# A change to a kernel

A Trainium2 kernel in raw Bass for eight cores. Each change is traced through the code before it is run; then its result is given, and at the end why.

## The inputs

From the reference program:

~~~python
D_MODEL = 1024
BATCH = 8
SEQ = 2048
DEPTH = 2
DEC_BATCH = 128
DEC_SEQ = 8
PAST_LEN = 16384
PAGE_SIZE = 128
LRU_WIDTH = 3 * D_MODEL // 2
LRU_BLOCKS = 8
LRU_BLOCK = LRU_WIDTH // LRU_BLOCKS
LRU_CONV = 4
LRU_C = 8.0
GLA_HEADS = 4
GLA_DK = D_MODEL // (2 * GLA_HEADS)
GLA_DV = D_MODEL // GLA_HEADS
GLA_RANK = 16
GLA_TAU = 16.0
GLA_CHUNK = 64
D_FF = ((8 * D_MODEL // 3 + 127) // 128) * 128
FFN_CONV = 3
NORM_EPS = 1e-6
IN_SIZES = (LRU_WIDTH, LRU_WIDTH, GLA_HEADS * GLA_DK, GLA_HEADS * GLA_DK, GLA_HEADS * GLA_DV,
            GLA_HEADS * GLA_DV, GLA_RANK, D_MODEL, D_MODEL)
N_IN = sum(IN_SIZES)
kernel_name = "hybrid_rglru_gla_convffn_adaln_step"
def setup_inputs(seed: int = 0) -> dict:
    key = jax.random.key(seed)
    ks = iter(jax.random.split(key, 40))
    f32 = jnp.float32
    def nrm(shape, scale=1.0):
        return jax.random.normal(next(ks), shape, f32) * scale
    D = D_MODEL
    a0 = jax.random.uniform(next(ks), (DEPTH, LRU_WIDTH), f32, 0.9, 0.999)
    s = a0 ** (1.0 / LRU_C)
    lam = jnp.log(s) - jnp.log1p(-s)
    return {
        'x_prompt': nrm((BATCH, SEQ, D)),
        'x_sample': nrm((DEC_BATCH, DEC_SEQ, D)),
        'c_prompt': nrm((BATCH, D)),
        'c_sample': nrm((DEC_BATCH, D)),
        'state_lru_h': nrm((DEPTH, DEC_BATCH, LRU_WIDTH)),
        'state_lru_conv': nrm((DEPTH, DEC_BATCH, LRU_CONV - 1, LRU_WIDTH)),
        'state_gla': nrm((DEPTH, DEC_BATCH, GLA_HEADS, GLA_DK, GLA_DV)),
        'state_ffn_conv': nrm((DEPTH, DEC_BATCH, FFN_CONV - 1, D_FF)),
        'ada_w': nrm((DEPTH, D, 6 * D), 0.3 * D ** -0.5),
        'ada_b': nrm((DEPTH, 6 * D), 0.01),
        'norm_mix_g': 1.0 + nrm((DEPTH, D), 0.02),
        'norm_ffn_g': 1.0 + nrm((DEPTH, D), 0.02),
        'w_in': nrm((DEPTH, D, N_IN), D ** -0.5),
        'lru_conv_w': nrm((DEPTH, LRU_CONV, LRU_WIDTH), LRU_CONV ** -0.5),
        'lru_conv_b': nrm((DEPTH, LRU_WIDTH), 0.01),
        'lru_wa': nrm((DEPTH, LRU_BLOCKS, LRU_BLOCK, LRU_BLOCK), LRU_BLOCK ** -0.5),
        'lru_ba': nrm((DEPTH, LRU_WIDTH), 0.01),
        'lru_wx': nrm((DEPTH, LRU_BLOCKS, LRU_BLOCK, LRU_BLOCK), LRU_BLOCK ** -0.5),
        'lru_bx': nrm((DEPTH, LRU_WIDTH), 0.01),
        'lru_lambda': lam,
        'gla_w_lr': nrm((DEPTH, GLA_RANK, GLA_HEADS * GLA_DK), GLA_RANK ** -0.5),
        'gla_b_lr': nrm((DEPTH, GLA_HEADS * GLA_DK), 0.01),
        'gla_norm_g': 1.0 + nrm((DEPTH, GLA_DV), 0.02),
        'w_branch_a': nrm((DEPTH, LRU_WIDTH, D), LRU_WIDTH ** -0.5),
        'w_branch_b': nrm((DEPTH, GLA_HEADS * GLA_DV, D), (GLA_HEADS * GLA_DV) ** -0.5),
        'w_out': nrm((DEPTH, D, D), D ** -0.5),
        'ffn_w_up': nrm((DEPTH, D, 2 * D_FF), D ** -0.5),
        'ffn_conv_w': nrm((DEPTH, FFN_CONV, D_FF), FFN_CONV ** -0.5),
        'ffn_conv_b': nrm((DEPTH, D_FF), 0.01),
        'ffn_w_down': nrm((DEPTH, D_FF, D), D_FF ** -0.5),
        'final_norm_g': 1.0 + nrm((D,), 0.02),
    }
~~~

## The kernel

This version passes the check below. Parts that the changes do not touch are left out, as marked.

~~~python
import numpy as np
from contextlib import ExitStack
import concourse.bass as bass
import concourse.mybir as mybir
from concourse.bass_utils import run_bass_kernel_spmd
F32 = mybir.dt.float32
BF16 = mybir.dt.bfloat16
AF = mybir.ActivationFunctionType
ALU = mybir.AluOpType
MUL, ADD = ALU.mult, ALU.add
NCORES = 8
D = 1024
# ... lines 13 to 22 left out
NMAX = 768
WMAX = 384
BLOCKS = [[(0, 384, 384, 0), (384, 384, 384, 0)],
          [(0, 384, 384, 0), (384, 384, 384, 0)],
          [(0, 256, 256, 0), (256, 384, 256, 128)]]
GN = [768, 768, 640]
NSQ = 2
# ... lines 30 to 47 left out
    def up(self, *key):
        assert key not in self.now, key
        self.n += self.step
        self.now[key] = self.n
        return self.sem, self.step
    def mark(self, *key):
        self.now[key] = self.n
    def at(self, *key):
        if self.book.final:
            return self.sem, self.known[key]
        return self.sem, self.step
class Ring:
    def __init__(self, tiles):
        self.tiles, self.i, self.free, self.place, self.was = tiles, 0, [None] * len(tiles), {}, {}
    def give(self, key, sig, *done):
        self.give_at(self.i % len(self.tiles), key, sig, *done)
        self.i += 1
    def give_at(self, i, key, sig, *done):
        assert key not in self.place, key
        self.place[key] = i
        self.was[key] = self.free[i]
        self.free[i] = (sig, done)
    def of(self, *key):
        return self.tiles[self.place[key]]
    def before(self, *key):
        was = self.was[key]
        return was and was[0].at(*was[1])
class Banks:
    RANGES = {"X": (0, 1, 2), "L": (3, 4), "G": (5, 6, 7), "H": (3, 5, 6, 7), "all": range(8), "out": range(6), "dn": range(4)}
    def __init__(self, tiles):
        self.tiles, self.free, self.place, self.i = tiles, [None] * len(tiles), {}, {}
    def take(self, name, key, sig, *done):
        nums = self.RANGES[name]
        i = self.i.get(name, 0)
        self.i[name] = i + 1
        return self.take_bank(nums[i % len(nums)], key, sig, *done)
    def take_bank(self, i, key, sig, *done):
        was, self.free[i] = self.free[i], (sig, done)
        self.place[key] = i
        return self.tiles[i], was and was[0].at(*was[1])
    def of(self, *key):
        return self.tiles[self.place[key]]
def wait_if(e, was):
    if was:
        e.wait_ge(*was)
# ... lines 93 to 98 left out
def slab_k(t, kc, ncols):
    return t[:, 0:kc * ncols].rearrange("p (k n) -> p k n", n=ncols)
# ... lines 101 to 106 left out
def program(book):
# ... lines 108 to 116 left out
    dada = din("ada_t", (2, 24, 128, 2048))
    dwqv = din("w_qv", (2, 6, 128, 4096))
# ... lines 119 to 140 left out
    with ExitStack() as ctx:
        def sb(name, shape, dt=F32):
            return ctx.enter_context(nc.sbuf_tensor(name, list(shape), dt))
        def sig(name, step=1):
            return Sig(book, ctx, nc, name, step)
# ... lines 146 to 149 left out
        hT = sb("hT", (128, 8, NMAX + 4), BF16)
        U = sb("U", (128, 28 * NMAX), BF16)
        yAT = [U[:, 0:12 * n].rearrange("p (c n) -> p c n", n=n) for n in GN]
        yBT = [U[:, 12 * n:20 * n].rearrange("p (c n) -> p c n", n=n) for n in GN]
# ... lines 154 to 158 left out
        GF = sb("GF", (128, 16 * WMAX), BF16)
        gf_t = [GF[:, i * 2 * WMAX:(i + 1) * 2 * WMAX].bitcast(F32) for i in range(8)]
        xb_t = [sb("xb%d" % i, (128, WMAX), BF16)[:, :] for i in range(6)]
        kes_t = [sb("kes%d" % i, (128, 512), BF16)[:, :] for i in range(2)]
        atm_t = [sb("atm%d" % i, (128, 512), BF16)[:, :] for i in range(2)]
        ONB = sb("ONB", (128, 3 * 1024), BF16)
# ... lines 165 to 170 stand in the diff
        kee = sb("kee", (128, 512), BF16)
        km_t = [sb("km%d" % i, (128, 512), BF16)[:, :] for i in range(2)]
        s0f_t = [GF[:, i * 1024:(i + 1) * 1024].bitcast(F32).rearrange("p (s v) -> p s v", v=256) for i in range(4)]
        qdm_t = [GF[:, 4096 + i * 512:4608 + i * 512].rearrange("p (s t) -> p s t", t=32) for i in range(2)]
        os_t = [GF[:, 5120 + i * 512:5632 + i * 512].bitcast(F32) for i in range(2)] + \
# ... lines 176 to 182 left out
        scT = sb("scT", (128, 8, 17), BF16)
# ... lines 184 to 215 left out
        banks = Banks([ctx.enter_context(nc.psum_tensor("ps%d" % i, [128, 512], F32))[:, :] for i in range(8)])
        konst = sig("konst")
        in_vec, in_c, in_lri, in_wlr = sig("in_vec", 16), sig("in_c", 16), sig("in_lri", 16), sig("in_wlr", 16)
        in_x = [sig("in_x%d" % k, 16) for k in range(8)]
        re_x = [sig("re_x%d" % k, 16) for k in range(8)]
        st_x, st_y = sig("st_x", 16), sig("st_y", 16)
# ... lines 222 to 227 stand in the diff
        set_act, set_dve = sig("set_act"), sig("set_dve")
        mod_pe, mod_dve = sig("mod_pe"), sig("mod_dve")
        nrm_pe, nrm_act, nrm_dve, halo = sig("nrm_pe"), sig("nrm_act"), sig("nrm_dve"), sig("halo")
        gla_pe, gla_act, gla_dve, gla_pool = sig("gla_pe"), sig("gla_act"), sig("gla_dve"), sig("gla_pool")
        lru_pe, lru_act, lru_dve, lru_pool = sig("lru_pe"), sig("lru_act"), sig("lru_dve"), sig("lru_pool")
        mrg_pe, mrg_act, mrg_dve = sig("mrg_pe"), sig("mrg_act"), sig("mrg_dve")
        prj_pe, prj_dve = sig("prj_pe"), sig("prj_dve")
        ffn_pe, ffn_act, ffn_dve = sig("ffn_pe"), sig("ffn_act"), sig("ffn_dve")
        def smp(g):
            return GROUPS[g][2]
        def ntile(g):
            return GROUPS[g][1] + (1 if smp(g) else 0)
        def unit(u):
# ... lines 241 to 248 stand in the diff
            return TA[g].get(u + 1, [])
        def merge_order():
            return [(0, 0), (1, 0), (0, 1), (1, 1)] + [(m, b) for m in range(2, 8) for b in range(2)]
        def heads_s(g, u):
            return SH.get(u, []) if smp(g) else []
# ... lines 254 to 257 left out
            return [(mo, b) for mo in range(5) for b in range(2)] + [(mo, b) for b in range(2) for mo in range(5, 8)]
        def next_norm(l, g):
# ... lines 260 to 265 stand in the diff
        s0fs = Ring([(s0f_t[i], s0_in[i], s0_out[i]) for i in range(4)])
        s0bs = Ring(s0b_t)
        Ts, Ms, Is, Gs, XCs = Ring(l_t[0:4]), Ring(l_t[4:8]), Ring(l_t[8:12]), Ring(l_t[12:16] + l_t[22:23]), Ring(l_t[16:22])
        xps = Ring([l_t[23][:, 0:192], l_t[23][:, 192:384]])
        def place_norm(l, g, which, order=None):
            for (k, b) in order or [(k, b) for b in range(2) for k in range(8)]:
                xbs.give(("sq", l, g, which, b, k), nrm_pe, l, g, which, b, k)
            if which < 2:
                for b in range(2):
                    for k in range(8):
                        gfs.give(("t", l, g, which, b, k), nrm_act, l, g, which, "h", b, k)
                    if BLOCKS[g][b][3]:
                        for k in range(8):
                            gfs.give(("ts", l, g, which, k), nrm_dve, l, g, which, "hs", k)
        def place_slabs(l, g):
            s = 2 * g + l
            order = [2, 1, 0, 3, 4] if s % 2 else [0, 1, 2, 3, 4]
            def put(where, key, sg, *done):
# ... lines 284 to 290 stand in the diff
            put("D", "gl0", lru_pe, "i", 1, 2)
# ... lines 292 to 320 stand in the diff
            place_slabs(l, g)
            for b in range(2):
                for h in range(4):
                    gfs.give(("e1", l, g, b, h), gla_dve, l, g, "cum", b, h)
# ... lines 325 to 342 left out
            for u in range(8):
                for ci in range(3):
                    XCs.give((l, g, u, ci), lru_dve, l, g, "yA", u, ci)
                    xbs.give(("xcb", l, g, u, ci), lru_pe, l, g, "i", u, 2)
                    Ts.give((l, g, u, ci), lru_dve, l, g, "scan", u, ci)
                    Ms.give((l, g, u, ci), lru_dve, l, g, "scan", u, ci)
                    Is.give((l, g, u, ci), lru_dve, l, g, "m1", u, ci)
# ... lines 350 to 363 stand in the diff
                if BLOCKS[g][b][3]:
                    xps.give(("fx", l, g, f), ffn_dve, l, g, "tap0s", f)
# ... lines 366 to 371 stand in the diff
                if g + 1 < NG:
# ... lines 373 to 377 left out
        def proj(e, out, wv, col0, src, c0, w, kc=8):
            for k in range(kc):
# ... lines 380 to 385 stand in the diff
            e.memset(identf, 1.0).then_inc(*konst.up("i0"))
# ... lines 387 to 431 left out
        def act_setup(e):
            e.wait_ge(*konst.at("all"))
            e.wait_ge(*in_c.at("c"))
            e.activation(out=scT[:], in_=cT, func=AF.Silu).then_inc(*set_act.up("sc"))
# ... lines 436 to 453 left out
        def pool_slab(e, name, l, g, src, n):
            t, land = slabs.of(name, l, g)
# ... lines 456 to 489 stand in the diff
            if 8 <= h < 12:
                e.wait_ge(*mod_dve.at(l, h, "whole"))
                e.tensor_scalar(out=modT[l][:, 2 * h:2 * h + 2, :], in0=modT[l][:, 2 * h:2 * h + 2, :], scalar1=0.5, scalar2=None,
                                op0=MUL).then_inc(*mod_dve.up(l, h))
            else:
                mod_dve.mark(l, h)
            if h in (7, 19):
                i = 0 if h == 7 else 1
                At, sc_off, gcol = ((A1[l], 8, V_GMIX), (A2[l], 32, V_GFFN))[i]
                e.wait_ge(*mod_dve.at(l, h))
                e.tensor_scalar(out=At[:], in0=modT[l][:, sc_off:sc_off + 8, :], scalar1=1.0, scalar2=None, op0=ADD).then_inc(*mod_dve.up(l, "one", i))
                e.wait_ge(*mod_dve.at(l, "one", i))
                e.tensor_tensor(out=At[:], in0=At[:], in1=bc3(vec[l][:, gcol:gcol + 8], 17), op=MUL).then_inc(*mod_dve.up(l, "fin", i))
# ... lines 503 to 639 left out
        def pe_qk(e, l, g, b, h):
            c0, w = BLOCKS[g][b][0:2]
            for name, freed in (("q", "qd"), ("k", "kd")):
# ... lines 643 to 645 left out
                ps, was = banks.take("GH"[1 - b], (name, l, g, b, h), gla_dve, l, g, freed, b, h)
# ... lines 647 to 694 left out
        def dve_qk(e, l, g, b, h):
# ... lines 696 to 704 left out
            K = banks.of("k", l, g, b, h)
            e.wait_ge(*gla_pe.at(l, g, "k", b, h))
            kd = e.tensor_tensor(out=KD[g][h][:, c0:c0 + w], in0=K[:, :w], in1=E2[:, :w], op=MUL)
            if not sw:
                kd.then_inc(*gla_dve.up(l, g, "kd", b, h))
            else:
                kd.then_inc(*gla_dve.up(l, g, "kd0", h))
# ... lines 712 to 715 left out
                e.tensor_tensor(out=kee[:, 128 * h:128 * h + 128], in0=K[:, pw:w], in1=E2[:, pw:w], op=MUL).then_inc(*gla_dve.up(l, g, "kd", b, h))
# ... lines 717 to 724 left out
        def pe_v(e, l, g, s, t):
            t_, landed_ = slab("v%d" % s, l, g)
            if t == 0:
                e.wait_ge(*landed_)
            wv = slab_k(t_, 8, 512)
            ps, was = banks.take("HG"[s], ("v", l, g, s, t), gla_act, l, g, "v", s, t)
            wait_if(e, was)
            for k in range(8):
                mm = e.matmul(ps, lhsT=hT[:, k, 3 + t * 128:3 + (t + 1) * 128], rhs=wv[:, k, :], start=k == 0, stop=k == 7)
            mm.then_inc(*gla_pe.up(l, g, "v", s, t))
# ... lines 735 to 756 stand in the diff
            AT, was = banks.take("G", ("at", l, g, t), gla_dve, l, g, "atm", t)
            wait_if(e, was)
            KT, was = banks.take("G", ("kt", l, g, t), gla_act, l, g, "kes", t)
# ... lines 760 to 765 left out
            for h in range(4):
                mm = e.matmul(AT[:, 128 * h:128 * h + 128], lhsT=KD[g][h][:, cs], rhs=QD[g][h][:, cs], start=True, stop=True)
            mm.then_inc(*gla_pe.up(l, g, "at", t))
        def act_kes(e, l, g, t):
            wait_if(e, kess.before(l, g, t))
            e.wait_ge(*gla_pe.at(l, g, "kt", t))
            e.copy(out=kess.of(l, g, t), in_=banks.of("kt", l, g, t)[:, 0:256].bitcast(BF16)).then_inc(*gla_act.up(l, g, "kes", t))
        def dve_atm(e, l, g, t):
            wait_if(e, atms.before(l, g, t))
            e.wait_ge(*gla_pe.at(l, g, "at", t))
            m = maskS if t == GROUPS[g][1] else maskP
            e.tensor_tensor(out=v3(atms.of(l, g, t)[:, :], 128), in0=v3(banks.of("at", l, g, t), 128), in1=bcm(m[:], 4),
                            op=MUL).then_inc(*gla_dve.up(l, g, "atm", t))
        def pe_tb(e, l, g, t):
            cs = slice(t * 128, (t + 1) * 128)
            kes, atm = kess.of(l, g, t), atms.of(l, g, t)
            e.wait_ge(*gla_act.at(l, g, "kes", t))
# ... lines 783 to 801 left out
        def dve_S(e, l, g, t):
            S = S32[l]
            for h in range(4):
                KV = banks.of("kv", l, g, t, h // 2)[:, (h % 2) * 256:(h % 2) * 256 + 256]
# ... lines 806 to 811 left out
                e.scalar_tensor_tensor(out=S[:, h, :], in0=S[:, h, :], scalar=scal, in1=KV, op0=MUL, op1=ADD).then_inc(*gla_dve.up(l, g, "S", t, h))
# ... lines 813 to 821 left out
        def act_osq(e, l, g, t):
# ... lines 823 to 826 left out
            for h in range(4):
                if s_tile:
                    O = os_t[h]
                    e.wait_ge(*gla_act.at(l, g, "os", h))
                else:
                    O = banks.of("o", l, g, t, h // 2)[:, (h % 2) * 256:(h % 2) * 256 + 256]
# ... lines 833 to 838 left out
        def act_ors(e, l, g, t):
            po = 12 * (t % 2)
            e.wait_ge(*gla_act.at(l, g, "sq", t, 3))
            e.activation(out=ssq[:, po + 4:po + 8], in_=ssq[:, po:po + 4], func=AF.Ln, scale=1.0 / DV, bias=epsc[:, 0:1]).then_inc(*gla_act.up(l, g, "oln", t))
            e.wait_ge(*gla_act.at(l, g, "oln", t))
            e.activation(out=ssq[:, po + 8:po + 12], in_=ssq[:, po + 4:po + 8], func=AF.Exp, scale=-0.5).then_inc(*gla_act.up(l, g, "ors", t))
        last_sq = [None]
        def dve_on(e, l, g, t):
            po = 12 * (t % 2)
            on = ons.of(l, g, t)
            wait_if(e, ons.before(l, g, t))
            e.wait_ge(*gla_act.at(l, g, "ors", t))
            for h in range(4):
                if t == GROUPS[g][1]:
                    O = os_t[h]
                else:
                    O = banks.of("o", l, g, t, h // 2)[:, (h % 2) * 256:(h % 2) * 256 + 256]
# ... lines 856 to 864 left out
                tr = e.transpose(out=ypv[:, c, :], in_=on[:, c * 128:(c + 1) * 128], identity=identb[:])
            tr.then_inc(*gla_pe.up(l, g, "yt", t))
# ... lines 867 to 873 stand in the diff
            steps = [(h, q) for h in range(4) for q in range(8)]
            def load(h, q):
                t, land, _ = s0fs.of(l, h, q)
                wait_if(e, s0fs.before(l, h, q))
                e.dma_start(out=t, in_=dsg[l, NSQ * q:NSQ * q + NSQ, h].rearrange("s k v -> k s v")).then_inc(*land.up(l, h, q))
            e.wait_ge(*gla_dve.at(l, g, "kd", 1, 3))
            for (h, q) in steps[0:4]:
                load(h, q)
            for i, (h, q) in enumerate(steps):
                sf, _, gone = s0fs.of(l, h, q)
# ... lines 884 to 887 left out
        def pool_sample(e, l, g, h, steps):
            t = GROUPS[g][1]
            kes = kess.of(l, g, t)
            if h == 0 and 0 in steps:
                e.wait_ge(*gla_act.at(l, g, "kes", t))
            if 0 in steps:
                wait_if(e, kms.before(l, h))
                e.tensor_tensor(out=v3(kms.of(l, h), 128), in0=bcm(kes[:, 128 * h:128 * h + 128], 4), in1=bc3(M4[:], 128),
                                op=MUL).then_inc(*gla_pool.up(l, g, "km", h))
            for q in steps:
                sf, land, _ = s0fs.of(l, h, q)
# ... lines 899 to 901 left out
        def pe_sample(e, l, g, h, steps):
# ... lines 903 to 913 left out
            O = banks.of("oS", l, g, h)
            for q in steps:
# ... lines 916 to 918 left out
                for jj in range(NSQ):
                    mm = e.matmul(O[rows, 0:256], lhsT=qdm[:, NSQ * q + jj, :], rhs=s0b[:, jj, :], start=False, stop=True, skip_group_check=True)
# ... lines 921 to 923 left out
                for jj in range(NSQ):
                    mm = e.matmul(KV[:, 256 * jj:256 * jj + 256], lhsT=km[rows, NSQ * (q % 2) + jj, :], rhs=vTM[g][rows, t, h * 256:(h + 1) * 256],
# ... lines 926 to 938 left out
        def dve_sample(e, l, g, h, steps):
            for q in steps:
                sf, land, _ = s0fs.of(l, h, q)
                KV = banks.of("kvS", l, h, q)
# ... lines 943 to 949 left out
        def pe_xl(e, l, g, u):
            g3, b = unit(u)
            c0, w = BLOCKS[g][b][0:2]
            t, landed_ = slab("xl%d" % g3, l, g)
            if b == 0:
                e.wait_ge(*landed_)
            for ci in range(3):
                ps, was = banks.take("X", ("xl", l, g, u, ci), lru_dve, l, g, "conv", u, ci)
                wait_if(e, was)
                proj(e, ps, tiled_view(t, 0, ci, 8), 0, hT, c0, w + 3).then_inc(*lru_pe.up(l, g, "xl", u, ci))
        def pe_gates(e, l, g, u):
            g3, b = unit(u)
            w = BLOCKS[g][b][1]
            ta, _ = slab("xl%d" % g3, l, g)
            tx, _ = slab("gl%d" % g3, l, g)
# ... lines 965 to 967 left out
            for ci in range(3):
                c = 3 * g3 + ci
                prs = [(pi - 7 * g3, k - 3 * g3) for pi, (k, m) in enumerate(LRU_PAIRS) if m == c]
                for name, wv, freed in (("r", wa, "tr"), ("i", wx, "ti")):
                    ps, was = banks.take("L", (name, l, g, u, ci), lru_act, l, g, freed, u, ci)
                    wait_if(e, was)
# ... lines 974 to 986 stand in the diff
        def act_xs(e, l, g, u):
# ... lines 988 to 991 left out
            for ci in range(3):
                c = 3 * g3 + ci
                xp3 = xps.of(l, g, u, ci)[:, 0:176].rearrange("p (j t) -> p j t", t=11)
                wait_if(e, xps.before(l, g, u, ci))
# ... lines 996 to 998 left out
                e.wait_ge(*lru_pe.at(l, g, "xl", u, ci))
# ... lines 1000 to 1002 left out
        def dve_conv(e, l, g, u, chunks=range(3)):
# ... lines 1004 to 1006 left out
            for ci in chunks:
                c = 3 * g3 + ci
                ps = banks.of("xl", l, g, u, ci)
                xc = XCs.of(l, g, u, ci)
                wait_if(e, XCs.before(l, g, u, ci))
# ... lines 1012 to 1059 left out
        def act_exps(e, l, g, u, after=None):
# ... lines 1061 to 1064 left out
            for ci in range(3):
                c = 3 * g3 + ci
                T, M = Ts.of(l, g, u, ci), Ms.of(l, g, u, ci)
# ... lines 1068 to 1073 left out
        def act_sqrt(e, l, g, u):
            w = BLOCKS[g][u % 2][1]
            for ci in range(3):
                M = Ms.of(l, g, u, ci)
                e.activation(out=M[:, :w], in_=M[:, :w], func=AF.Sqrt, scale=-1.0, bias=1.0).then_inc(*lru_act.up(l, g, "sq", u, ci))
        def dve_scan(e, l, g, u, ci):
# ... lines 1080 to 1082 left out
            T, M, I_, G, xc = [r.of(l, g, u, ci) for r in (Ts, Ms, Is, Gs, XCs)]
# ... lines 1084 to 1105 left out
            if b > 0:
                e.wait_ge(*lru_dve.at(l, g, "hs", u - 1, ci))
            elif g > 0:
                e.wait_ge(*lru_dve.at(l, g - 1, "hs", u + 1, ci))
# ... lines 1110 to 1112 left out
            e.tensor_copy(out=HS[l][:, c:c + 1], in_=xc[:, pw - 1:pw]).then_inc(*lru_dve.up(l, g, "hs", u, ci))
# ... lines 1114 to 1116 left out
            e.tensor_tensor(out=yAT[g][:, c, c0:c0 + w], in0=xc[:, :w], in1=G[:, :w], op=MUL).then_inc(*lru_dve.up(l, g, "yA", u, ci))
        def pe_branches(e, l, g):
# ... lines 1119 to 1122 left out
            pe_xl(e, l, g, 0)
            pe_heads(e, l, g, 0)
# ... lines 1125 to 1131 stand in the diff
                    pe_tb(e, l, g, t)
                for t in TN[g].get(u, []):
# ... lines 1134 to 1141 left out
                        pe_v(e, l, g, 0, t)
                    pe_heads(e, l, g, 1)
# ... lines 1144 to 1151 stand in the diff
                    pe_ta(e, l, g, GROUPS[g][1])
                for h in heads_s(g, u):
                    pe_sample(e, l, g, h, range(4))
        def act_branches(e, l, g):
# ... lines 1156 to 1169 left out
            for u in range(8):
# ... lines 1171 to 1193 left out
                elif u == 1:
                    for t in range(3):
                        act_v(e, l, g, 1, t)
                act_sqrt(e, l, g, u)
# ... lines 1198 to 1205 stand in the diff
                    act_kes(e, l, g, GROUPS[g][1])
            if smp(g):
                act_osq(e, l, g, GROUPS[g][1])
                act_ors(e, l, g, GROUPS[g][1])
        def dve_branches(e, l, g):
# ... lines 1211 to 1222 left out
            for u in range(1, 9):
# ... lines 1224 to 1236 left out
                    dve_atm(e, l, g, t)
                for h in heads_s(g, u):
# ... lines 1239 to 1244 stand in the diff
                    dve_sample(e, l, g, h, range(4))
            if smp(g):
# ... lines 1247 to 1249 left out
        def pool_branches(e, l, g):
            def put(name):
# ... lines 1252 to 1262 stand in the diff
                for t in tiles_at(g, u):
# ... lines 1264 to 1271 stand in the diff
                    put("ab0")
                    put("ab1")
                elif u == 7:
                    if not smp(g):
                        put("ab2")
                    put("ab3")
                    put("ab4")
                for h in heads_s(g, u):
# ... lines 1280 to 1290 stand in the diff
                    e.dma_start(out=t[:, 2048:4096], in_=dwmg[l, 1]).then_inc(*land.up("mg01", l, g))
        def sp_branches_out(e, l, g):
            if smp(g):
# ... lines 1294 to 1303 left out
        def pe_G(e, l, g, m, name="all"):
            if m < 2:
                t, landed_ = slab("mg01", l, g)
                off = 2048 * m
            else:
                t, land = scgs.of("mg", l, g, m)
                landed_, off = land.at("mg", l, g, m), 0
            e.wait_ge(*landed_)
            for b in range(2):
                c0, w = BLOCKS[g][b][0:2]
                for i, x in enumerate("AB"):
                    ps, was = banks.take(name, ("g" + x, l, g, m, b), mrg_act, l, g, x, m, b)
                    wait_if(e, was)
                    proj(e, ps, tiled_view(t, off + 1024 * i, 0, 8), 0, hT, 3 + c0, w).then_inc(*mrg_pe.up(l, g, "g" + x, m, b))
        def act_G(e, l, g, m):
            for b in range(2):
                w = BLOCKS[g][b][1]
                for x in "AB":
                    wait_if(e, gfs.before("g" + x, l, g, m, b))
                    e.wait_ge(*mrg_pe.at(l, g, "g" + x, m, b))
                    e.activation(out=gfs.of("g" + x, l, g, m, b)[:, :w], in_=banks.of("g" + x, l, g, m, b)[:, :w],
                                 func=AF.Tanh, scale=0.5).then_inc(*mrg_act.up(l, g, x, m, b))
        def pe_merge(e, l, g):
# ... lines 1327 to 1330 left out
            for (m, b) in merge_order():
                t, landed_ = slab("ab%d" % m, l, g)
                if b == 0:
                    e.wait_ge(*landed_)
# ... lines 1335 to 1337 left out
                wv = tiled_view(t, 0, 0, 12)
                for k in range(12):
                    if m == 0 and k in (0, 9):
                        e.wait_ge(*lru_dve.at(l, g, "yA", (4 if k == 0 else 6) + b, 2))
                    mm = e.matmul(PA[:, :w], lhsT=wv[:, k, :], rhs=yAT[g][:, k, c0:c0 + w], start=k == 0, stop=k == 11)
                mm.then_inc(*mrg_pe.up(l, g, "A", m, b))
                PB, was = banks.take("all", ("B", l, g, m, b), mrg_dve, l, g, "B", m, b)
                wait_if(e, was)
                if m == 0:
                    e.wait_ge(*gla_dve.at(l, g, "yB", ntile(g) - 1 if b else BLOCKS[g][0][2] // 128 - 1))
# ... lines 1348 to 1356 stand in the diff
                    e.wait_ge(*s0fs.of(l, 3, q)[2].at(l, 3, q))
                e.wait_ge(*gla_dve.at(l, g, "on", GROUPS[g][1], 3))
            for m in range(0 if smp(g) else 2, 8):
                act_G(e, l, g, m)
        def dve_merge(e, l, g):
            for (m, b) in merge_order():
                c0, w = BLOCKS[g][b][0:2]
                for x in "AB":
                    gt = gfs.of("g" + x, l, g, m, b)
                    e.wait_ge(*mrg_act.at(l, g, x, m, b))
                    e.wait_ge(*mrg_pe.at(l, g, x, m, b))
                    e.scalar_tensor_tensor(out=gt[:, :w], in0=gt[:, :w], scalar=1.0, in1=banks.of(x, l, g, m, b)[:, :w],
                                           op0=ADD, op1=MUL).then_inc(*mrg_dve.up(l, g, x, m, b))
# ... lines 1370 to 1378 stand in the diff
                pool_slab(e, "ab2", l, g, dwab[l, 2], 2560)
            for m in range(8):
                if m < 6:
# ... lines 1382 to 1389 stand in the diff
                    pool_slab(e, "o%d" % (m - 3), l, g, dwo[l, m - 3], 4096)
            for j in range(2):
                pool_slab(e, "up%d" % j, l, g, dwup[l, j], 4096)
        def dve_resid(e, l, g, name, mo, b, gate_off):
            c0, w, pw, sw = BLOCKS[g][b]
            ps = banks.of(name, l, g, mo, b)
# ... lines 1396 to 1400 left out
            if sw:
# ... lines 1402 to 1405 left out
                e.tensor_tensor(out=v3(tmp, 8), in0=v3(ps[:, pw:w], 8), in1=bc3(modT[l][:, gate_off + mo, 1:17], 8), op=MUL).then_inc(*prj_dve.up(l, g, name, "s", mo))
# ... lines 1407 to 1409 left out
        def pe_out(e, l, g):
            ts = [slab("o%d" % i, l, g) for i in range(2)]
            for t, landed_ in ts:
                e.wait_ge(*landed_)
            for b in range(2):
                c0, w = BLOCKS[g][b][0:2]
                for mo in range(8):
                    ps, was = banks.take("out", ("out", l, g, mo, b), prj_dve, l, g, "out", mo, b)
                    wait_if(e, was)
                    wv = slab_k(ts[mo // 4][0], 8, 512)
                    for k in range(8):
                        if mo == 0:
                            e.wait_ge(*mrg_dve.at(l, g, "add", k, b))
                        mm = e.matmul(ps[:, :w], lhsT=wv[:, k, (mo % 4) * 128:(mo % 4) * 128 + 128], rhs=mrgT[g][:, k, c0:c0 + w], start=k == 0, stop=k == 7)
# ... lines 1424 to 1475 left out
        def pe_up(e, l, g):
            for i, (f, b) in enumerate(up_items()):
                c0, w = BLOCKS[g][b][0:2]
                j, ci = f // 2, f % 2
                t, landed_ = slab("up%d" % j, l, g)
# ... lines 1481 to 1788 left out
def kernel(x_prompt, x_sample, c_prompt, c_sample, state_lru_h, state_lru_conv, state_gla, state_ffn_conv,
# ... lines 1790 to 1821 left out
    def retile(wm):
        wm = np.asarray(wm, f32)
        L, K, M = wm.shape
# ... lines 1825 to 1836 left out
    up = retile(ffn_w_up).reshape(2, 22, 2, 128, 1024).transpose(0, 1, 3, 2, 4)
# ... lines 1838 to 1861 left out
        for g, (t0, nt, smp) in enumerate(GROUPS):
# ... lines 1863 to 1889 left out
        for g, (t0, nt, smp) in enumerate(GROUPS):
# ... lines 1891 to 1903 left out
~~~

## The check

Each version is built for the chip and then run in the instruction-level simulator with its race detector on. The run must end, and the outputs must be finite and agree with the reference within bounds. A version can fail by a data race, a semaphore race, a deadlock, NaN or inf, wrong values, a read of memory that it has not written, or a refusal by the build. The simulator fills memory that was never written with NaN and refuses most reads of bytes that still belong to an earlier tile.

## Change 1, to the kernel above

~~~diff
--- before.py
+++ after.py
@@ -165,6 +165,7 @@
         on_t = [ONB[:, i * 1024:(i + 1) * 1024] for i in range(3)]
         QD = [[R2[:, h * n:(h + 1) * n] for h in range(4)] for n in GN]
         KD = [[R2[:, (4 + h) * n:(5 + h) * n] for h in range(4)] for n in GN]
+        og1_t, modg_t = GF[:, 0:4096], GF[:, 4096:6144]
         scg_t = [R2[:, i * 2048:(i + 1) * 2048] for i in range(3)]
         l_t = [xTf[:, i * WMAX:(i + 1) * WMAX] for i in range(16)] + \
               [R2[:, 6144 + i * 2 * WMAX:6144 + (i + 1) * 2 * WMAX].bitcast(F32) for i in range(8)]
@@ -222,6 +223,7 @@
         in_lc, in_fc = sig("in_lc", 16), sig("in_fc", 16)
         out_lc, out_fc, out_S, out_p = sig("out_lc", 16), sig("out_fc", 16), sig("out_S", 16), sig("out_p", 16)
         landed = [sig("landed%d" % i, 16) for i in range(5)]
+        landed_og, landed_mod = sig("landed_og", 16), sig("landed_mod", 16)
         landed_mg = [sig("landed_mg%d" % i, 16) for i in range(3)]
         s0_in = [sig("s0_in%d" % i, 16) for i in range(4)]
         s0_out = [sig("s0_out%d" % i, 16) for i in range(4)]
@@ -241,8 +243,18 @@
             return u // 2, u % 2
         TA = [{2: [0], 3: [1], 4: [2], 5: [3], 6: [4], 7: [5]}] * 2 + [{2: [0], 3: [1], 4: [2], 5: [3]}]
         TN = [{4: [0], 5: [1], 6: [2], 7: [3], 8: [4, 5]}] * 2 + [{4: [0], 5: [1], 6: [2], 7: [3], 8: [4]}]
-        GATES = [{5: [0], 6: [1]}] * 2 + [{8: [0, 1]}]
+        GATES = [{6: [0], 7: [1]}] * 2 + [{8: [0, 1]}]
         SH = {3: [0], 4: [1], 5: [2], 6: [3]}
+        def og_items(g, u):
+            if smp(g):
+                return [(4 * (u - 2) + cc, b) for cc in range(4) for b in range(2)] if u in (2, 3) else []
+            return [(4 * (u % 2) + cc, u // 2 - 1) for cc in range(4)] if 1 < u < 6 else []
+        def mods_br(l, g, u):
+            if g or u > 5:
+                return []
+            places = ["", "g", "gDDBB", "g", "gCCEE", "g"]
+            h = (8, 10)[l] + sum(len(s) for s in places[:u])
+            return [(h + i, x) for i, x in enumerate(places[u])]
         def tiles_at(g, u):
             return TA[g].get(u, [])
         def next_tile(g, u):
@@ -260,6 +272,8 @@
             return (1, g, 0) if l == 0 else (1, g, 2)
         slabs = Ring([(slab_t[i], landed[i]) for i in range(5)])
         scgs = Ring([(scg_t[i], landed_mg[i]) for i in range(3)])
+        modgs = Ring([(modg_t, landed_mod)])
+        mod_at = {}
         gfs = Ring(gf_t)
         xbs = Ring(xb_t)
         kess, atms, ons, kms, qdms = Ring(kes_t), Ring(atm_t), Ring(on_t), Ring(km_t), Ring(qdm_t)
@@ -284,7 +298,21 @@
                 slabs.give_at(order["ABCDE".index(where)], (key, l, g), sg, l, g, *done)
             if s == 0:
                 for i in range(4):
-                    slabs.give_at(order[i], ("mod", 0, i), mod_pe, 0, 2 * i + 1)
+                    slabs.give_at(order[i], ("mod", 0, 2 * i), mod_pe, 0, 2 * i + 1)
+                    for j in range(2):
+                        mod_at[(0, 2 * i + j)] = (slabs, ("mod", 0, 2 * i), j)
+            def put_mods(u, *names):
+                ms = mods_br(l, g, u)
+                for i, (h, x) in enumerate(ms):
+                    if x == "g" and not names:
+                        modgs.give(("mod", l, h), mod_pe, l, h)
+                        mod_at[(l, h)] = (modgs, ("mod", l, h), 0)
+                    elif x in names and ms[i - 1][1] != x:
+                        slabs.give_at(order["ABCDE".index(x)], ("mod", l, h), mod_pe, l, h + 1)
+                        for j in range(2):
+                            mod_at[(l, h + j)] = (slabs, ("mod", l, h), j)
+            for u in range(6):
+                put_mods(u)
             put("A", "xl0", lru_pe, "i", 1, 2)
             put("B", "q", gla_pe, "q", 1, 3)
             put("C", "k", gla_pe, "k", 1, 3)
@@ -292,29 +320,29 @@
             put("E", "v0", gla_pe, "v", 0, ntile(g) - 1)
             put("E", "xl1", lru_pe, "i", 3, 2)
             put("B", "v1", gla_pe, "v", 1, ntile(g) - 1)
+            put_mods(2, "D", "B")
             put("C", "gl1", lru_pe, "i", 3, 2)
             put("A", "og0", gla_pe, "og", 3, 1)
-            put("D", "og1", gla_pe, "og", 7, 1)
+            if smp(g):
+                put("D", "og1", gla_pe, "og", 7, 1)
             put("B", "xl2", lru_pe, "i", 5, 2)
-            put("A", "gl2", lru_pe, "i", 5, 2)
+            put("A" if smp(g) else "D", "gl2", lru_pe, "i", 5, 2)
+            put_mods(4, "C", "E")
             put("E", "xl3", lru_pe, "i", 7, 2)
             put("C", "gl3", lru_pe, "i", 7, 2)
-            put("D", "mg01", mrg_pe, "gB", 1, 1)
+            put("D" if smp(g) else "A", "mg01", mrg_pe, "gB", 1, 1)
             for m in range(8):
-                put("BADECBAD"[m], "ab%d" % m, mrg_pe, "B", m, 1)
+                put(("BADECBAD" if smp(g) else "BDAECBAD")[m], "ab%d" % m, mrg_pe, "B", m, 1)
             for i in range(2):
                 put("EC"[i], "o%d" % i, prj_pe, "out", 4 * i + 3, 1)
             for j in range(11):
                 put("BADECBADECB"[j], "up%d" % j, ffn_pe, "uv", 2 * j + 1, 1)
             for mo in range(8):
                 put("ADECBADE"[mo], "dn%d" % mo, prj_pe, "dn", mo, 1)
-        MODS = {("mrg", 0, 0): [(0, h) for h in range(8, 20)],
-                ("ffn", 0, 0): [(0, h) for h in range(20, 24)] + [(1, h) for h in range(0, 8)],
-                ("mrg", 1, 0): [(1, h) for h in range(8, 24)]}
+        MODS = {("ffn", 0, 0): [(0, h) for h in range(21, 24)] + [(1, h) for h in range(0, 10)] + [(1, 23)]}
         def mods_at(name, l, g, i, n):
             hs = MODS.get((name, l, g), [])
-            per = -(-len(hs) // n)
-            return hs[i * per:(i + 1) * per]
+            return [m for j, m in enumerate(hs) if j * n // len(hs) == i]
         def place(l, g):
             if l == 0 and g == 0:
                 place_norm(0, 0, 0)
@@ -350,14 +378,15 @@
                     Gs.give((l, g, u, ci), lru_dve, l, g, "yA", u, ci)
                     if BLOCKS[g][u % 2][3]:
                         xps.give((l, g, u, ci), lru_dve, l, g, "conv", u, ci)
+            if not smp(g):
+                for i in range(6 if g else 8):
+                    gfs.free[i] = (gla_pe, (l, g, "og", 7, 1))
             for m in range(8):
                 for b in range(2):
                     for x in "AB":
                         gfs.give(("g" + x, l, g, m, b), mrg_dve, l, g, "add", m, b)
                 if m < 6:
                     scgs.give(("mg", l, g, m + 2), mrg_pe, l, g, "gB", m + 2, 1)
-                for (lm, h) in mods_at("mrg", l, g, m, 8):
-                    scgs.give(("mod", lm, h), mod_pe, lm, h)
             place_norm(l, g, 1)
             for i, (f, b) in enumerate(up_items()):
                 gfs.give(("cv", l, g, f, b), ffn_dve, l, g, "act", f, b)
@@ -366,6 +395,7 @@
             for j in range(12):
                 for (lm, h) in mods_at("ffn", l, g, j, 12):
                     scgs.give(("mod", lm, h), mod_pe, lm, h)
+                    mod_at[(lm, h)] = (scgs, ("mod", lm, h), 0)
             if l == 0:
                 place_norm(1, g, 0, dn_order())
             else:
@@ -380,6 +410,8 @@
                 mm = e.matmul(out[:, :w], lhsT=wv[:, k, col0:col0 + 128], rhs=src[:, k, c0:c0 + w], start=k == 0, stop=k == kc - 1)
             return mm
         def slab(name, l, g):
+            if name == "og1" and not smp(g):
+                return og1_t, landed_og.at(l, g)
             t, land = slabs.of(name, l, g)
             return t, land.at(name, l, g)
         def pool_setup(e):
@@ -456,34 +488,35 @@
             wait_if(e, slabs.before(name, l, g))
             e.dma_start(out=t[:, 0:n], in_=src).then_inc(*land.up(name, l, g))
         def pool_mod_first(e):
-            for i in range(4):
-                t, land = slabs.of("mod", 0, i)
-                e.dma_start(out=t[:, 0:2048], in_=dada[0, 2 * i]).then_inc(*land.up("mod", 0, i, 0))
-                e.dma_start(out=t[:, 2048:4096], in_=dada[0, 2 * i + 1]).then_inc(*land.up("mod", 0, i))
+            for h in range(8):
+                pool_mod(e, 0, h)
         def pool_mod(e, l, h):
-            t, land = scgs.of("mod", l, h)
-            wait_if(e, scgs.before("mod", l, h))
-            e.dma_start(out=t, in_=dada[l, h]).then_inc(*land.up("mod", l, h))
+            ring, key, half = mod_at[(l, h)]
+            t, land = ring.of(*key)
+            if half == 0:
+                wait_if(e, ring.before(*key))
+            e.dma_start(out=t[:, 2048 * half:2048 * half + 2048], in_=dada[l, h]).then_inc(*land.up("mod", l, h))
         def pe_mod(e, l, h, name="all"):
-            if (l, h) == (0, 0):
+            pe_mods(e, l, [h], name)
+        def pe_mods(e, l, hs, name):
+            if hs[0] == 0 and l == 0:
                 e.wait_ge(*set_act.at("sc"))
-            if l == 0 and h < 8:
-                t, land = slabs.of("mod", 0, h // 2)
-                e.wait_ge(*land.at("mod", 0, h // 2))
-                wv = slab_k(t[:, 2048 * (h % 2):2048 * (h % 2) + 2048], 8, 256)
-            else:
-                t, land = scgs.of("mod", l, h)
-                e.wait_ge(*land.at("mod", l, h))
-                wv = slab_k(t, 8, 256)
-            ps, was = banks.take(name, ("mod", l, h), mod_dve, l, h)
+            ps, was = banks.take(name, ("mods", l, hs[0]), mod_dve, l, hs[-1])
             wait_if(e, was)
-            pv = ps[:, 0:34].rearrange("p (m s) -> p m s", s=17)
-            for mi in range(2):
-                for k in range(8):
-                    mm = e.matmul(pv[:, mi, :], lhsT=wv[:, k, mi * 128:(mi + 1) * 128], rhs=scT[:, k, :], start=k == 0, stop=k == 7)
-            mm.then_inc(*mod_pe.up(l, h))
+            for i, h in enumerate(hs):
+                ring, key, half = mod_at[(l, h)]
+                t, land = ring.of(*key)
+                e.wait_ge(*land.at("mod", l, key[2] if ring is not slabs else key[2] + 1))
+                wv = slab_k(t[:, 2048 * half:2048 * half + 2048], 8, 256)
+                mod_in[(l, h)] = ps[:, 34 * i:34 * i + 34].rearrange("p (m s) -> p m s", s=17)
+                for mi in range(2):
+                    for k in range(8):
+                        mm = e.matmul(mod_in[(l, h)][:, mi, :], lhsT=wv[:, k, mi * 128:(mi + 1) * 128], rhs=scT[:, k, :],
+                                      start=k == 0, stop=k == 7)
+                mm.then_inc(*mod_pe.up(l, h))
+        mod_in = {}
         def dve_mod(e, l, h):
-            pv = banks.of("mod", l, h)[:, 0:34].rearrange("p (m s) -> p m s", s=17)
+            pv = mod_in[(l, h)]
             e.wait_ge(*mod_pe.at(l, h))
             e.tensor_tensor(out=modT[l][:, 2 * h:2 * h + 2, :], in0=pv, in1=bc3(vec[l][:, V_ADAB + 2 * h:V_ADAB + 2 * h + 2], 17),
                             op=ADD).then_inc(*mod_dve.up(l, h, "whole"))
@@ -735,22 +768,21 @@
         def act_v(e, l, g, s, t):
             e.wait_ge(*gla_pe.at(l, g, "v", s, t))
             e.copy(out=vTM[g][:, t, s * 512:(s + 1) * 512], in_=banks.of("v", l, g, s, t)).then_inc(*gla_act.up(l, g, "v", s, t))
-        def pe_og(e, l, g, s):
-            t_, landed_ = slab("og%d" % s, l, g)
-            e.wait_ge(*landed_)
-            for cc in range(4):
-                for b in range(2):
-                    c0, w = BLOCKS[g][b][0:2]
-                    ps, was = banks.take("G", ("og", l, g, 4 * s + cc, b), gla_act, l, g, "og", 4 * s + cc, b)
-                    wait_if(e, was)
-                    proj(e, ps, slab_k(t_, 8, 512), cc * 128, hT, 3 + c0, w).then_inc(*gla_pe.up(l, g, "og", 4 * s + cc, b))
-        def act_og(e, l, g, s):
-            for cc in range(4):
-                for b in range(2):
-                    c0, w = BLOCKS[g][b][0:2]
-                    e.wait_ge(*gla_pe.at(l, g, "og", 4 * s + cc, b))
-                    e.activation(out=yBT[g][:, 4 * s + cc, c0:c0 + w], in_=banks.of("og", l, g, 4 * s + cc, b)[:, :w],
-                                 func=AF.Silu).then_inc(*gla_act.up(l, g, "og", 4 * s + cc, b))
+        def pe_og(e, l, g, items):
+            for (c, b) in items:
+                t_, landed_ = slab("og%d" % (c // 4), l, g)
+                if c % 4 == 0 and b == 0:
+                    e.wait_ge(*landed_)
+                c0, w = BLOCKS[g][b][0:2]
+                ps, was = banks.take("G", ("og", l, g, c, b), gla_act, l, g, "og", c, b)
+                wait_if(e, was)
+                proj(e, ps, slab_k(t_, 8, 512), c % 4 * 128, hT, 3 + c0, w).then_inc(*gla_pe.up(l, g, "og", c, b))
+        def act_og(e, l, g, items):
+            for (c, b) in items:
+                c0, w = BLOCKS[g][b][0:2]
+                e.wait_ge(*gla_pe.at(l, g, "og", c, b))
+                e.activation(out=yBT[g][:, c, c0:c0 + w], in_=banks.of("og", l, g, c, b)[:, :w],
+                             func=AF.Silu).then_inc(*gla_act.up(l, g, "og", c, b))
         def pe_ta(e, l, g, t):
             cs = slice(t * 128, (t + 1) * 128)
             s_tile = t == GROUPS[g][1]
@@ -867,7 +899,7 @@
         def dve_yB(e, l, g, t):
             ypv = banks.of("yt", l, g, t).bitcast(BF16).rearrange("p (c t) -> p c t", t=128)
             e.wait_ge(*gla_pe.at(l, g, "yt", t))
-            e.wait_ge(*gla_act.at(l, g, "og", 7, 1))
+            e.wait_ge(*gla_act.at(l, g, "og", 7, 0 if t * 128 < BLOCKS[g][0][1] else 1))
             yb = yBT[g][:, 0:8, t * 128:(t + 1) * 128]
             e.tensor_tensor(out=yb, in0=ypv, in1=yb, op=MUL).then_inc(*gla_dve.up(l, g, "yB", t))
         def sp_sample(e, l, g):
@@ -974,13 +1006,13 @@
                     for ii, (pi, k) in enumerate(prs):
                         mm = e.matmul(ps[:, :w], lhsT=wv[:, pi, :], rhs=xbs.of("xcb", l, g, u, k)[:, :w], start=ii == 0, stop=ii == len(prs) - 1)
                     mm.then_inc(*lru_pe.up(l, g, name, u, ci))
-        def pe_gl(e, l, g, u):
+        def pe_gl(e, l, g, u, chunks):
             g3, b = unit(u)
             c0, w = BLOCKS[g][b][0:2]
             t, landed_ = slab("gl%d" % g3, l, g)
-            if b == 0:
+            if b == 0 and 0 in chunks:
                 e.wait_ge(*landed_)
-            for ci in range(3):
+            for ci in chunks:
                 ps, was = banks.take("L", ("gl", l, g, u, ci), lru_act, l, g, "ge", u, ci)
                 wait_if(e, was)
                 proj(e, ps, tiled_view(t, 0, ci, 8), 0, hT, 3 + c0, w).then_inc(*lru_pe.up(l, g, "gl", u, ci))
@@ -1125,7 +1157,7 @@
             pe_lr(e, l, g, 1)
             pe_xl(e, l, g, 1)
             for u in range(8):
-                pe_gl(e, l, g, u)
+                pe_gl(e, l, g, u, range(1 if og_items(g, u - 1)[3:] and not smp(g) else 0, 3))
                 for h in heads_s(g, u - 1):
                     pe_sample(e, l, g, h, range(4, 8))
                 for t in tiles_at(g, u):
@@ -1144,8 +1176,12 @@
                 elif u == 1:
                     for t in range(ntile(g)):
                         pe_v(e, l, g, 1, t)
-                elif u < 4:
-                    pe_og(e, l, g, u - 2)
+                pe_og(e, l, g, og_items(g, u)[:3])
+                if mods_br(l, g, u):
+                    pe_mods(e, l, [h for h, _ in mods_br(l, g, u)], "L")
+                if og_items(g, u) and not smp(g):
+                    pe_gl(e, l, g, u + 1, [0])
+                pe_og(e, l, g, og_items(g, u)[3:])
                 for m in GATES[g].get(u, []):
                     pe_G(e, l, g, m, "G")
                 if smp(g) and u == 3:
@@ -1198,8 +1234,7 @@
                 if u == 1:
                     for t in range(3, ntile(g)):
                         act_v(e, l, g, 1, t)
-                elif 1 < u < 4:
-                    act_og(e, l, g, u - 2)
+                act_og(e, l, g, og_items(g, u))
                 for m in GATES[g].get(u, []):
                     act_G(e, l, g, m)
                 if smp(g) and u == 3:
@@ -1239,6 +1274,8 @@
                     dve_qdm(e, l, g, h)
                 if u < 7:
                     dve_conv(e, l, g, u + 1)
+                for h, _ in mods_br(l, g, u):
+                    dve_mod(e, l, h)
                 if smp(g) and u == 3:
                     dve_atm(e, l, g, GROUPS[g][1])
                 for h in heads_s(g, u):
@@ -1252,11 +1289,18 @@
                 src, n = {"v": (dwqv, 4096), "og": (dwqv, 4096), "xl": (dwxl, 3968), "gl": (dwgl, 3968), "ab": (dwab, 2560)}[name[:-1]]
                 i = int(name[-1]) + {"v": 2, "og": 4}.get(name[:-1], 0)
                 pool_slab(e, name, l, g, src[l, i], n)
+            def mods(u, places):
+                for h, x in mods_br(l, g, u):
+                    if x in places:
+                        pool_mod(e, l, h)
             pool_xcb(e, l, g, 0)
             put("xl1")
             pool_xcb(e, l, g, 1)
             put("v1")
             put("gl1")
+            if not smp(g):
+                e.wait_ge(*gla_dve.at(l, g, "kd", 1, 3))
+            mods(1, "g")
             for u in range(1, 8):
                 for h in heads_s(g, u - 1):
                     pool_sample(e, l, g, h, range(4, 8))
@@ -1264,8 +1308,11 @@
                     pool_Sb(e, l, g, t)
                 if u == 1:
                     put("og0")
-                    put("og1")
-                elif u == 3:
+                    if smp(g):
+                        put("og1")
+                    else:
+                        e.dma_start(out=og1_t, in_=dwqv[l, 5]).then_inc(*landed_og.up(l, g))
+                elif u == 3 and g > 0:
                     put("xl3")
                     put("gl3")
                 elif u == 5:
@@ -1280,11 +1327,16 @@
                     pool_sample(e, l, g, h, range(4))
                 if u < 7:
                     pool_xcb(e, l, g, u + 1)
-                if u == 1:
+                mods(u + 1, "BCDE")
+                mods(u + 1, "g")
+                if u == (1 if g else 2):
                     put("xl2")
-                elif u == 2:
+                if u == 2:
                     put("gl2")
-                elif u == 3:
+                if u == 4 and g == 0:
+                    put("xl3")
+                    put("gl3")
+                if u == (3 if smp(g) else 4):
                     t, land = slabs.of("mg01", l, g)
                     wait_if(e, slabs.before("mg01", l, g))
                     e.dma_start(out=t[:, 0:2048], in_=dwmg[l, 0]).then_inc(*land.up("mg01", l, g, 0))
@@ -1348,9 +1400,6 @@
                 proj(e, PB, tiled_view(t, 1536, 0, 8), 0, yBT[g], c0, w).then_inc(*mrg_pe.up(l, g, "B", m, b))
                 if b == 1 and m < 6:
                     pe_G(e, l, g, m + 2)
-                if b == 1:
-                    for (lm, h) in mods_at("mrg", l, g, m, 8):
-                        pe_mod(e, lm, h)
         def act_merge(e, l, g):
             if smp(g):
                 for q in range(4, 8):
@@ -1370,9 +1419,6 @@
                 e.wait_ge(*mrg_dve.at(l, g, "B", m, b))
                 e.tensor_tensor(out=mrgT[g][:, m, c0:c0 + w], in0=gfs.of("gA", l, g, m, b)[:, :w], in1=gfs.of("gB", l, g, m, b)[:, :w],
                                 op=ADD).then_inc(*mrg_dve.up(l, g, "add", m, b))
-                if b == 1:
-                    for (lm, h) in mods_at("mrg", l, g, m, 8):
-                        dve_mod(e, lm, h)
         def pool_merge(e, l, g):
             e.wait_ge(*gla_pe.at(l, g, "oS", 3, 7) if smp(g) else gla_pe.at(l, g, "o", GROUPS[g][1] - 1, 3))
             if smp(g):
@@ -1382,8 +1428,6 @@
                     t, land = scgs.of("mg", l, g, m + 2)
                     wait_if(e, scgs.before("mg", l, g, m + 2))
                     e.dma_start(out=t, in_=dwmg[l, m + 2]).then_inc(*land.up("mg", l, g, m + 2))
-                for (lm, h) in mods_at("mrg", l, g, m, 8):
-                    pool_mod(e, lm, h)
                 if m < 3:
                     pool_slab(e, "ab%d" % (m + 5), l, g, dwab[l, m + 5], 2560)
                 elif m < 5:
~~~

### Trace

1. The hunks in order.
- `og1_t` = GF[:, 0:4096] and `modg_t` = GF[:, 4096:6144]. New semaphores `landed_og` and `landed_mod`.
- GATES moves for g<2 from u=5,6 to u=6,7. `og_items` and `mods_br` are new.
- `modgs` ring of one slot, and the `mod_at` map.
- place_slabs: first mods keyed `("mod",0,2i)`, new `put_mods`, og1 out of the slab ring for g<2, slabs re-lettered.
- MODS only for ("ffn",0,0). `gfs.free[i]` is overridden for g<2.
- `pool_mod`, `pe_mods`, `dve_mod` are rewritten. `pe_og`/`act_og` take items. `dve_yB` waits for og (7,0) or (7,1).
- `pe_gl` takes chunks. PE, Act, DVE and Pool branch orders change. Merge mods are removed.

2. Mods coverage. `places` lengths by u are 0,1,5,1,5,1, total 13. For l=0 the base is 8: u=1 h=8; u=2 h=9..13; u=3 h=14; u=4 h=15..19; u=5 h=20. The ffn list takes (0,21..23), (1,0..9), (1,23), so layer 0 is complete. For l=1 the base is 10: u=1 h=10; u=2 11..15; u=3 16; u=4 17..21; u=5 22. With 23 from ffn, layer 1 is complete. The ffn list has 3+10+1 = 14 entries over n=12, `j*12//14`: j=0,1→0, j=2→1, ..., j=7→6, j=8→6, j=13→11. Every entry lands in a unique i.

3. `put_mods` trips. At u=2, ms = [(9,g),(10,D),(11,D),(12,B),(13,B)]. With no names only h=9 goes to modgs. With ("D","B"): i=1, x=D, the previous is g, so a slab is given for 10 with done `mod_pe,0,11`; i=2's previous is D, skipped; i=3 gives B for 12. When names are empty, `x in names` is False. At u=4, C for 16 and E for 18. The key third element is h, and `land.at("mod", l, key[2]+1)` is the second half's landing. At u=2 key 10 waits for (0,11), right. For the first mods key ("mod",0,2i) waits 2i+1, right. Are intermediate increments of 16 on one slab semaphore ambiguous? Half 0 and half 1 are both in flight and the wait is on the total of both, so the total can be reached only when all 32 have come. Later slab loads on that semaphore wait for PE to have read.

4. Pool order against slab Ring order. For g=0, D: gl0 (done "i",1,2), then mod 10, then gl2, then ab1, and so on. B: q, v1, mod12, xl2, ab0. C: k, gl1, mod16, gl3. E: v0, xl1, mod18, xl3. A: xl0, og0, mg01, ab2. `mods(u+1,"BCDE")` at u=1 loads mod 10..13: D waits for ("i",1,2), B waits for v1's ("v",1,ntile-1). PE does v1 at u=1; the gates of unit 1 fall around PE step u=0 or 1. Pool then loads mods at the end of its u=1 step, before PE u=2. `mods(2,"g")` loads h=9, which waits for mod_pe(0,8), done by PE at u=1.

5. Does Pool block ahead of something that PE needs? At Pool's u=1 end the order is pool_xcb(2), mods B..E, g(9). mod 9's wait is PE mods at u=1, which needs mod 8 landed (loaded before the loop after kd(1,3)). Every Pool result that PE needs before that is already issued. At u=2 Pool: og0 was issued at u=1; og0 on A waits for xl0's ("i",1,2), same as before. At u=2 end: xcb(3), mods(3,"g") = h 14 waits mod_pe(0,9), PE u=2. PE at u=2: og_items(2)[:3] = (0,0),(1,0),(2,0), then mods 9..13, then gl(3,[0]), then og (3,0). PE's gl(3,[0]) with b=1 needs no landing. Then u=2 Pool puts xl2 on B (waits mod_pe(0,13)) and gl2 on D (waits mod_pe(0,11)). PE reaches those at u=2 without them, since unit 4's xl is needed only later. This closes.

6. Pool u=3 for g=0: no xl3; the end has xcb(4), mods(4,"BCDE") = 16,17 on C (waits gl1's "i",3,2), 18,19 on E (xl1's "i",3,2), then g 15, which waits mod_pe(0,14) at PE u=3. xcb(4) needs xl2, already issued. At u=3, C's listed release is `lru_pe "i",3,2`, while gl1 is also used by pe_gl(3): PE performs gl for unit 3 before unit 3's gates if the gates of u come after `pe_gl(u)`. Chunk 0 of gl 3 is now at u=2, still earlier. For gl0 the release is ("i",1,2), same relation. For u=4, u=3's items [3:] is nonempty so pe_gl(4) would start at chunk 1, and chunk 0 is issued at u=3 end.

7. gl(4,[0]) at u=3: b=0 and 0 in chunks, so PE waits gl2 landing. gl2 was issued by Pool at u=2, and D's wait is mod_pe(0,11), PE u=2. Closed. At u=5, pe_gl(6,[0]) waits for gl3, g=0: Pool puts it in u=4's end, after mods(5,"BCDE") (empty) and mods(5,"g") = h 20, which waits mod_pe(0,15) at PE u=4. xl3 waits mod_pe(0,19), E, at PE u=4. PE at u=4 does mods 15..19 needing nothing from Pool's later steps. C/gl3 waits mod_pe(0,17). For xl(6): where PE issues it in u=5 is left out, but Pool's xl3 issue depends only on PE u=4. mg01 on A waits gla_pe og (3,1).

8. og0 release (3,1): for g<2, items u=2: c 0..3,b0; u=3: c 4..7,b0; u=4: c 0..3,b1; u=5: c 4..7,b1. So (3,1) is at u=4, last [3:]. The Pool mg01 wait occurs at u=4 end; PE completes u=4 without it. g=1: Pool at u=3 puts xl3 (E waits xl1's "i",3,2) and gl3 (C, gl1); u=1 xl2 on B waits v1; u=2 gl2 on D waits gl0's ("i",1,2). Placement with no mods matches. ab for g<2: BDAECBAD; D was gl2, done ("i",5,2); A was mg01, done ("gB",1,1). Pool puts ab0, ab1 at u=5 (B after xl2 "i",5,2; D after gl2 "i",5,2). u=7: ab2 on A waits gB(1,1), and GATES now place m=1 at PE u=7. Then ab3 (E, waits "i",7,2) and ab4 (C). All are in PE u=7 or earlier, with needs of Pool such as xcb(7), issued at u=6. Closed.

9. DVE/PE bank cycles. `pe_mods(..., "L")` takes a bank in L = (3,4). Its predecessor is lru_act's release and its successor is a lru take that waits mod_dve(l, hs[-1]). DVE does mods after conv(u+1). Does DVE before that need PE work that follows the mods' bank? PE at u=2: mods, gl(3,[0]) takes the other L bank; the next L take waits for mod_dve(13). DVE at step u=2 does scan(1) and conv(3), which need xl(3) issued by PE. The PE site of pe_xl(u+1) is in left-out lines of step u, 1125-1151, ahead of the og line or after it; xl uses X banks, so L does not gate it unless L takes lie between. If `pe_gates(u+1)` lay between, DVE conv would precede gates as it feeds xcb. Printed lines show no cycle.

10. `mod_dve` ordering: the release of a mods bank is mod_dve(l, hs[-1]). For h 19: `up(l,h)` when 8<=h<12 else `mark`. `mod_dve.mark(l,h)` stores the current count after "whole". For h=19 the mark precedes "one" and fin, fine. Bank write after start=True clears has_written for the whole bank: five groups in sequence of 34 columns each, max 170. Each inner (h, mi) group finishes before the next begins, so the cleared bits harm no open sum. But DVE reads the bank for h=9 on mod_pe(0,9) while PE still writes h=10 into the same bank.

11. That access is followed. `mm.then_inc(*mod_pe.up(l, h))` is inside the `for i, h` loop, and `dve_mod` waits only `mod_pe.at(l, h)`, then reads `mod_in[(l,h)]`, columns 34i:34i+34 of the bank, 128 partitions. PE meanwhile issues matmuls to columns 34(i+1).. of the same bank and quadrants. The Trainium skill's PSUM page says any two engines on one bank × quadrant collide even at disjoint columns, and bank must be guarded, not address. Nothing makes PE wait for mod_dve between h's in a group. Is there a cover: does DVE arrive only after the group? DVE's step comes after conv(u+1), whose xl(u+1) matmuls may be before the mods; no semaphore after the group is printed in `dve_mod`. If xl(u+1) came after the mods on PE, the conv wait would imply that all mods finished, since PE completes matmuls in order.

12. Place of pe_xl(u+1): the prologue has pe_xl 0, then pe_xl 1 before the loop. So inside step u the xl issued is for u+2, if unit 1 is already issued before u=0. `dve_conv(u+1)` at u=2 needs xl(3), issued in step 1 of PE, before step 2's mods. So conv does not cover. Gates (u) and their Act results feed DVE's scans, whose index inside DVE's step is lagged (`for u in range(1, 9)`, scan of u-1). DVE step 2 includes `dve_atm` for the tile of u=3, from pe_ta, and its place in PE's step u is in left-out lines. Thus no printed wait orders DVE's read of h=9 after PE's h=13 writes.

13. Other GF concern: `og1_t` covers gf_t 0..5 (1536 bytes-pairs: each 768 columns, 4096/768 → tiles 0–5), modg 4096:6144 → tiles 5–7. The override `range(6 if g else 8)` sets release at og(7,1); mod h=20 at u=5 is read before the [3:] og items, so (7,1) follows it in PE order. E1/E2 use ends at kd(1,3), which Pool waits for. For g=1 the next user tiles 6,7 keep their old release. In g=0, the first GATE is now u=6, after og(7,1) at u=5. Closed.

14. Weighed: buffers, slab placements and queue orders close. The shared bank between PE's later mods and DVE's earlier read is unordered within a group of five. The race detector is on and PSUM bank conflicts count. The possibility remains that DVE always lags or the left-out lines order it. The forecast is a race on the mods' PSUM bank, in g=0, l=0, u=2.

Verdict before the run: it fails with a data race (chance of passing: 36 in 100).

### Result

The version failed with a data race.

~~~text
PsumBankConflict: PSUM bank conflict (core 0): DVE READ(ps3) and the earlier PE WRITE(ps3) both use PSUM bank 3, partitions 0-31, and nothing orders them: the earlier instruction is PE instruction #750 and engine DVE is only synchronized with PE instructions through #686.
Prior Instruction I-942 :  PE Matmult out=[dt.float32@ps3_set+153:[[512, 128], [1, 17]]] in=[dt.bfloat16@scT_set+119:[[136, 128], [1, 17]], dt.bfloat16@slab1_set+3968:[[4096, 128], [1, 128]]] start_tensor_calc=False stop_tensor_calc=True tile_size=(128, 128) tile_position=(0, 0)  update:S[mod_pe]++1
Current Instruction I-29046 : DVE TensorTensor out=[dt.float32@modT0_set+306:[[816, 128], [1, 34]]] in=[dt.float32@ps3_set:[[512, 128], [1, 34]], dt.float32@vecs0_set+18:[[260, 128], [1, 2], [0, 17]]] op=AluOpType.add  update:S[mod_dve]++1
~~~

## Trying a fix

Step 11 found this. PE #750, output ps3+153 = 34·4+17, is the last matmul of h=13; DVE reads ps3's first 34 columns for h=9, ordered only through #686, 64 matmuls earlier. `dve_mod` must wait for its bank group's last `mod_pe` count, which `pe_mods` knows as `hs[-1]`.

~~~diff
--- before.py
+++ after.py
@@ -509,14 +509,15 @@
                 e.wait_ge(*land.at("mod", l, key[2] if ring is not slabs else key[2] + 1))
                 wv = slab_k(t[:, 2048 * half:2048 * half + 2048], 8, 256)
-                mod_in[(l, h)] = ps[:, 34 * i:34 * i + 34].rearrange("p (m s) -> p m s", s=17)
+                pv = ps[:, 34 * i:34 * i + 34].rearrange("p (m s) -> p m s", s=17)
+                mod_in[(l, h)] = pv, hs[-1]
                 for mi in range(2):
                     for k in range(8):
-                        mm = e.matmul(mod_in[(l, h)][:, mi, :], lhsT=wv[:, k, mi * 128:(mi + 1) * 128], rhs=scT[:, k, :],
+                        mm = e.matmul(pv[:, mi, :], lhsT=wv[:, k, mi * 128:(mi + 1) * 128], rhs=scT[:, k, :],
                                       start=k == 0, stop=k == 7)
                 mm.then_inc(*mod_pe.up(l, h))
         mod_in = {}
         def dve_mod(e, l, h):
-            pv = mod_in[(l, h)]
-            e.wait_ge(*mod_pe.at(l, h))
+            pv, last = mod_in[(l, h)]
+            e.wait_ge(*mod_pe.at(l, last))
             e.tensor_tensor(out=modT[l][:, 2 * h:2 * h + 2, :], in0=pv, in1=bc3(vec[l][:, V_ADAB + 2 * h:V_ADAB + 2 * h + 2], 17),
                             op=ADD).then_inc(*mod_dve.up(l, h, "whole"))
~~~

Every DVE read of a shared bank now follows the group's last matmul, and the next taker of the bank already waits for `mod_dve` of `hs[-1]`. DVE consumed the group in one loop anyway, and no matmul inside a group waits for an earlier `dve_mod`, so no new cycle arises. Groups of one keep their wait. The remaining risk is a second fault behind this early stop, likely in the moved slabs or in left-out readers of `modT`. Chance of passing: 77 in 100.

The patched version passed the check.

The run confirms that with the wait moved to `mod_pe.at(l, last)` the check passes, so the second fault that the forecast allowed for did not show; the patched version was not run on a chip. The patch cures the fault: no later matmul of the group is left to meet the read. It gives up the overlap of DVE's first adds with PE's remaining matmuls of the group, and keeps the shared bank.

## Why change 1 failed

Two engines may not access one PSUM bank and quadrant at once, even at disjoint columns; the message and the Trainium skill's PSUM page agree. The last count covers the group because matmuls complete in program order. Before the change, `banks.take` gave every `h` its own bank, so its own count sufficed. A run on a chip could go wrong too: the page reports error 1004 and wrong data for colliding reads.

The trace in hindsight. Steps 10 and 11 decided it: the increment stands inside the loop, and DVE waits only for its own `h` while PE writes the same bank. Step 12 ruled out cover from `dve_conv`, but its placing of `pe_xl` and the tile work rested partly on left-out lines. The first result settles that doubt: DVE was ordered only behind the group's first `h`. Step 12's rule that step `u` issues the xl for `u+2` is false: no `pe_xl` call follows the mods within a step, so in `l = 0`, `g = 0` unit 4's xl would stand ahead of step 2's mods and wait for `xl2`, whose load waits for `mod_pe` of h=13, and the passing run did not hang. Its finding that `dve_conv` gives no cover still holds, since no xl follows the mods in the step.

Step 2's "Every entry lands in a unique i" holds only in the sense that each entry gets exactly one `i`; an `i` may hold two entries, as the step's own list shows for 0 and 6. It did not affect the finding. Step 4's "around PE step u=0 or 1" and step 9's "scan(1)" were guesses. Step 13's "1536 bytes-pairs" should be 1536 bytes, which is 768 two-byte columns; its tile numbers are right.

Step 14's "buffers, slab placements and queue orders close" is borne out as far as the check goes, since the patched version passed with those parts unchanged.

To carry over. When a change packs several small matmul results into one PSUM bank and the same quadrants, check that no reader on another engine can run while a matmul still writes there: the reader waits for the last matmul of the group, or the later matmuls wait for the reader. Disjoint columns do not prevent a bank conflict.
